# Two transformer blocks with Fourier mixing, attention and squared-ReLU MLPs

A Trainium2 kernel in Tile, and a series of changes to it. Each change is traced through the code, then its result is given.

The kernel keeps a 256-token, 2048-wide activation in `xT` and runs a Fourier-mixing block and an attention block, each followed by a squared-ReLU MLP. Weights stream from HBM as [P, 2, 512] units in the order of the list `units`; `take` hands them out in that order, and `prepare` splits a slot's unit into high and low parts for the matmuls. `run_slots` walks the list `slots`: at slot j it prepares up to slot j + 2 (one less before the matmuls of a slot in `evac_first`), issues that slot's matmuls, evacuates PSUM in `post`, then runs the functions that `late` holds for that slot. Modulation units that are not taken before the slots start ride in `sl.pre`, and `mod_end` turns their sums into columns of `gg`, `A2` and `shz`. The framework derives semaphores from the order in which accesses are issued, so a reader must be issued after its writer.

## The inputs

The reference program's inputs, by name, type and shape:

~~~text
x: float32 [1, 256, 2048]
c: float32 [1, 2048]
ctx: float32 [1, 256, 2048]
c_ctx: float32 [2048]
w_mod: float32 [1, 2048, 12288]
b_mod: float32 [1, 12288]
norm_g: float32 [1, 4, 2048]
w_mlp_in: float32 [1, 2048, 8192]
w_mlp_out: float32 [1, 8192, 2048]
fnet_w_out: float32 [1, 2048, 2048]
hgrn_w_in: float32 [0, 2048, 10240]
hgrn_lb: float32 [1, 2, 2048]
hgrn_gnorm: float32 [0, 128]
hgrn_w_out: float32 [0, 2048, 2048]
diff_w_qkv: float32 [0, 2048, 6144]
diff_lambda: float32 [0, 4, 128]
diff_subln: float32 [0, 256]
diff_w_out: float32 [0, 2048, 2048]
g_attn_2: float32 [1, 2048]
w_in_2: float32 [1, 2048, 6152]
b_f_2: float32 [1, 8]
g_out_sb_2: float32 [1, 1024]
g_out_fox_2: float32 [1, 1024]
w_out_2: float32 [1, 2048, 2048]
g_mlp_2: float32 [1, 2048]
w_up_2: float32 [1, 2048, 8192]
w_down_2: float32 [1, 8192, 2048]
g_final_2: float32 [2048]
~~~

## The kernel

This version passes the check below. Parts that the changes do not touch are left out, as marked.

~~~python
from contextlib import ExitStack, contextmanager
import concourse.bass as bass
import concourse.tile as tile
from concourse import mybir
from concourse._compat import with_exitstack
F32 = mybir.dt.float32
F32R = mybir.dt.float32r
AF = mybir.ActivationFunctionType
ALU = mybir.AluOpType
AX = mybir.AxisListType
P = 128
D = 2048
T = 256
FF = 8192
NT = D // P
EPS = 1e-6
HD = 128
QSCALE = HD ** -0.5
RAW = 7
WFB = 7
SPLIT = 3
AHEAD = 2
SPACING = 6
WD = T + 2
V_C, V_BMOD, V_NG, V_GATTN, V_GMLP, V_GFIN, V_GOUT = 0, 1, 7, 11, 12, 13, 14
NVEC = 15
SH1, SC1, G1, SH2, SC2, G2 = range(6)
C_CS = 0
C_ID = 1024
C_NU = C_ID + 128
C_NONE = C_NU + 128
C_MSTR = C_NONE + 128
C_MNEG = C_MSTR + 384
C_SEL = C_MNEG + 384
C_BF = C_SEL + 20
NCST = C_BF + 1
class Slot:
    __slots__ = ("w", "pe", "pre", "post", "pre_split", "post_split", "keep")
    def __init__(self, w, pe, post=None):
        self.w, self.pe, self.post, self.pre, self.pre_split, self.post_split = w, pe, post, [], None, None
        self.keep = "spl"
@with_exitstack
def two_blocks(ctx: ExitStack, tc: tile.TileContext, xtok, vecs_in, cst_in, w8_in,
               wmod, wf, w1, w2, win, wout, wup, wdown, out):
    nc = tc.nc
    pool = lambda name, bufs=1, **kw: tc.tile_pool(name=name, bufs=bufs, reuse_waits="tile", **kw)
    const = ctx.enter_context(pool("const"))
    tmp = ctx.enter_context(pool("tmp"))
    rawp = ctx.enter_context(pool("raw", RAW))
    nc.scalar.preload_act_table_set("natural_log_exp_and_others")
    ph = {}
    @contextmanager
    def banks(n):
        with pool("psg", n, space=bass.MemoryType.PSUM) as g, pool("pss", 8 - n, space=bass.MemoryType.PSUM) as s:
            ph["g"], ph["s"] = g, s
            yield
    act, dve, pe = nc.scalar, nc.vector, nc.tensor
    copy = act.copy
    def tt(o, a, b, op):
        dve.tensor_tensor(o, a, b, op)
    def stt(o, a, s, b, op0, op1):
        dve.scalar_tensor_tensor(o, a, s, b, op0, op1)
    def pt(o, a, b, op):
        nc.gpsimd.tensor_tensor(o, a, b, op)
    def mm(o, l, r, start, stop):
        pe.matmul(o, l, r, start=start, stop=stop)
    def t256(tag="t", bufs=5):
        return tmp.tile([P, T], F32, tag=tag, name=tag, bufs=bufs)
    def gps():
        return ph["g"].tile([P, 512], F32, tag="g", name="g")
    def sps():
        return ph["s"].tile([P, 512], F32, tag="s", name="s")
    f32 = lambda ap: ap.bitcast(F32)
    order = ctx.enter_context(ExitStack())
    order.enter_context(tc.manual_schedule(engines={mybir.EngineType.PE}))
    vec = const.tile([P, NVEC, 16], F32, name="vec")
    nc.sync.dma_start(vec, vecs_in)
    xT = const.tile([P, NT, T], F32, name="xT")
    yacc = const.tile([P, NT, T], F32, name="yacc")
    eps = const.tile([P, 1], F32, name="eps")
    ones = const.tile([P, P], F32, name="ones")
    one = const.tile([P, 1], F32, name="one")
    dve.memset(eps, EPS)
    dve.memset(ones, 1.0 / D)
    dve.memset(one, 1.0)
    shz = const.tile([P, 16, 2], F32, name="shz")
    dve.memset(shz, 0.0)
    cst_h = {}
    C = lambda c0, n, p=P: cst_h[0][0:p, c0 - 1024:c0 - 1024 + n]
    mods = const.tile([P, 6, 16], F32, name="mods")
    A1 = const.tile([P, 16], F32, name="A1")
    A2 = const.tile([P, 16], F32, name="A2")
    gg = const.tile([P, 2, 16], F32, name="gg")
    units = []
    state = {"dma": 0}
    raws = {}
    room = {"raw": RAW, "wf": WFB}
    def feed():
        while state["dma"] < len(units) and room[units[state["dma"]][0]]:
            ring, ap = units[state["dma"]]
            room[ring] -= 1
            r = (rawp if ring == "raw" else ph["wf"]).tile([P, 2, 512], F32, tag=ring, name=ring)
            nc.sync.dma_start(r, ap)
            raws.setdefault(ring, []).append(r)
            state["dma"] += 1
    def take(ring="raw"):
        return raws[ring].pop(0)
    def taken(ring="raw"):
        room[ring] += 1
        feed()
    s_c = const.tile([P, 16], F32, name="s_c")
    def silu():
        c = vec[:, V_C]
        act.activation(s_c, c, AF.Exp, scale=-1.0)
        dve.tensor_scalar_add(s_c, s_c, 1.0)
        dve.reciprocal(s_c, s_c)
        tt(s_c, s_c, c, ALU.mult)
    sbc = const.tile([P, D], F32, name="sbc")
    macc = const.tile([P, 6, 16, 2], F32, name="macc")
    def spread(ident):
        for i in range(4):
            ps = gps()
            for k in range(4):
                mm(ps[:, k * P:(k + 1) * P], s_c[:, 4 * i + k:4 * i + k + 1].to_broadcast([P, P]), ident, True, True)
            copy(sbc[:, i * 512:(i + 1) * 512], ps)
    def mod_units(v, cg):
        return [wmod[v, 4 * cg + i // 2, i % 2] for i in range(8)]
    def mod_part(v, cg, i, raw):
        f, h = 4 * cg + i // 2, i % 2
        r = raw.rearrange("p a b -> p (a b)")
        dve.scalar_tensor_tensor(r, r, 1.0, sbc[:, h * 1024:(h + 1) * 1024], ALU.mult, ALU.mult,
                                 accum_out=macc[:, v, f, h:h + 1])
    def mod_end(v, cg, fs=range(4)):
        sl = slice(4 * cg + fs[0], 4 * cg + fs[-1] + 1)
        o = mods[:, v, sl]
        tt(o, macc[:, v, sl, 0], macc[:, v, sl, 1], ALU.add)
        tt(o, o, vec[:, V_BMOD + v, sl], ALU.add)
        if v in (SC1, SC2):
            stt((A1 if v == SC1 else A2)[:, sl], o, 1.0, vec[:, V_NG + (0 if v == SC1 else 2), sl], ALU.add, ALU.mult)
        elif v == SH1:
            dve.tensor_scalar_mul(o, o, float(T))
        elif v == SH2:
            dve.tensor_copy(shz[:, sl, 0], o)
        elif v in (G1, G2):
            j = 0 if v == G1 else 1
            tt(gg[:, j, sl], o, vec[:, V_NG + 1 + 2 * j, sl], ALU.mult)
    def newton(r, m, y0, w):
        stt(w, m, EPS, y0, ALU.add, ALU.mult)
        stt(w, w, -0.5, y0, ALU.mult, ALU.mult)
        stt(r, w, 1.5, y0, ALU.add, ALU.mult)
    def rstd(m, r, shape, tag):
        y0 = tmp.tile(shape, F32, tag=tag + "y", name="y0", bufs=1)
        w = tmp.tile(shape, F32, tag=tag + "w", name="w", bufs=1)
        act.activation(w, m, AF.Ln, bias=eps)
        act.activation(y0, w, AF.Exp, scale=-0.5)
        newton(r, m, y0, w)
    def sum_sq(ss, src, first):
        if first:
            act.square(ss, src)
        else:
            q = t256("sq", 3)
            act.square(q, src)
            tt(ss, ss, q, ALU.add)
    def rb_of(ss):
        ps = sps()
        mm(ps[:, 0:T], ones, ss, True, True)
        r = t256("rb", 2)
        rstd(ps[:, 0:T], r, [P, T], "rb")
        return r
    def xx_tile():
        return ph["act"].tile([P, 2 * WD], F32R, tag="act", name="act")
    def split_scaled(x, g):
        o = xx_tile()
        act.activation(o[:, 0:T], x, AF.Copy, scale=g)
        stt(o[:, T:512], x, g, f32(o[:, 0:T]), ALU.mult, ALU.subtract)
        return o
    def split_act(x, alloc):
        o = alloc()
        copy(o[:, 0:T], x)
        tt(o[:, T:512], x, f32(o[:, 0:T]), ALU.subtract)
        return o
# ... lines 182 to 184 left out
    cur = {"j": 0}
    def after(n, fn):
        late.setdefault(cur["j"] + n, []).append(fn)
    def mm_wide(ps, hi, lo, x, start, stop):
        if stop:
            mm(ps[:, 0:T], lo, x[:, 0:T], False, False)
        mm(ps, hi, x[:, 0:512], start, stop)
        if not stop:
            mm(ps[:, 0:T], lo, x[:, 0:T], False, False)
    def joined(ps, p=P):
        t = t256()[0:p]
        copy(t, ps[0:p, T:512])
        tt(t, ps[0:p, 0:T], t, ALU.add)
        return t
    def fan(w, mgs, ks, get_x, evac, kind="w", wd=512):
        made = []
        for mg in mgs:
            ps = {}
            prs = [(ks[i], ks[i + 1]) for i in range(0, len(ks), 2)]
            for i, pr in enumerate(prs):
                def run(hi, lo, mg=mg, ps=ps, pr=pr, first=(i == 0), last=(i == len(prs) - 1)):
                    if first:
                        for m in range(4 if kind == "w" else 2):
                            ps[m] = gps()
                    if kind == "w":
                        for m in range(4):
                            o = ps[m][:, 0:wd]
                            c = slice(m * P, m * P + P)
                            for kk in range(2):
                                x = get_x(pr[kk])
                                if wd == 512:
                                    mm_wide(ps[m], hi[:, kk, c], lo[:, kk, c], x, first and kk == 0, last and kk == 1)
                                    continue
                                mm(o, hi[:, kk, c], x[:, 0:wd], first and kk == 0, False)
                                mm(o, hi[:, kk, c], x[:, wd:2 * wd], False, False)
                                mm(o, lo[:, kk, c], x[:, 0:wd], False, last and kk == 1)
                    else:
                        for m in range(2):
                            o = ps[m]
                            for kk in range(2):
                                x = get_x(pr[kk])
                                xh = x[:, m * P:m * P + P]
                                mm(o, xh, hi[:, kk], first and kk == 0, False)
                                mm(o, x[:, T + m * P:T + m * P + P], hi[:, kk], False, False)
                                mm(o, xh, lo[:, kk], False, last and kk == 1)
                post = None
                if i == len(prs) - 1:
                    def post(mg=mg, ps=ps):
                        rest = [evac(mg, m, ps[m]) for m in range(4 if kind == "w" else 2)]
                        pending.extend(fn for fn in rest if fn is not None)
                assert pr[0] % 2 == 0 and pr[1] == pr[0] + 1
                made.append(Slot(w[mg, pr[0] // 2], run, post))
        slots.extend(made)
        return made
    def fan_halves(w, mg, ks, get_x, whole, first_half, second_half):
        ps, kept = {}, []
        prs = [(ks[i], ks[i + 1]) for i in range(0, len(ks), 2)]
        halved = lambda ap, h: ap[:, 0:512].rearrange("p (s t) -> p s t", s=2)[:, :, h * P:h * P + P]
        def rest():
            for m in range(4):
                ps2 = gps()[:, 0:T]
                for n, (pr, hi) in enumerate(kept):
                    for kk in range(2):
                        mm(ps2.rearrange("p (s t) -> p s t", s=2), hi[:, kk, m * P:m * P + P],
                           halved(get_x(pr[kk]), 1), n + kk == 0, n == len(kept) - 1 and kk == 1)
                second_half(m, ps2)
        for i, pr in enumerate(prs):
            def run(hi, lo, i=i, pr=pr):
                last = i == len(prs) - 1
                for m in range(4):
                    c = slice(m * P, m * P + P)
                    if i == 0:
                        ps[m] = gps()
                    for kk in range(2):
                        x = get_x(pr[kk])
                        if i < whole:
                            mm(ps[m], hi[:, kk, c], x[:, 0:512], i + kk == 0, False)
                        else:
                            mm(halved(ps[m], 0), hi[:, kk, c], halved(x, 0), False, False)
                        mm(ps[m][:, 0:T], lo[:, kk, c], x[:, 0:T], False, last and kk == 1)
                if i >= whole:
                    kept.append((pr, hi))
                if last:
                    first_half(ps)
                    rest()
            made = Slot(w[mg, pr[0] // 2], run)
            if i >= whole:
                made.keep = "fin"
            slots.append(made)
    spl = {}
    pending = []
    def settle():
        while pending:
            pending.pop(0)()
    def prepare(j):
        sl = slots[j]
        for ap, fn in sl.pre:
            fn(take())
            taken()
        if sl.pre_split:
            sl.pre_split()
        raw = take()
        hi = ph[sl.keep].tile([P, 2, 512], F32R, tag="hi", name="hi")
        lo = ph["spl"].tile([P, 2, 512], F32R, tag="lo", name="lo")
        copy(hi, raw)
        tt(lo, raw, f32(hi), ALU.subtract)
        spl[j] = (hi, lo)
        taken()
        if sl.post_split:
            sl.post_split()
    prepared = [0]
    def prepare_to(n):
        while prepared[0] < min(len(slots), n):
            prepare(prepared[0])
            prepared[0] += 1
    def run_slots(upto, step=None):
        while cur["j"] < upto:
            j = cur["j"]
            post, early = slots[j].post, j in evac_first
            prepare_to(j + AHEAD + (0 if early else 1))
            settle()
            slots[j].pe(*spl.pop(j))
            if post:
                post()
                if j in closing:
                    settle()
                elif early:
                    prepare_to(j + AHEAD + 1)
            for fn in late.pop(j, []):
                fn()
            if step is not None:
                step()
            cur["j"] = j + 1
        settle()
    XX = {}
    uu = {}
    raw_u = lambda l: [("raw", ap) for ap in l]
    phases = [mod_units(SC1, cg) + mod_units(SH1, cg) for cg in range(4)]
    halves = [mod_units(SC1, 3)[4 * h:4 * h + 4] + mod_units(SH1, 3)[4 * h:4 * h + 4] for h in range(2)]
    for ms, gs in ((phases[0], (0, 1)), (phases[1], (2, 3)), (phases[2] + halves[0], (4, 5, 6)), (halves[1], (7,))):
        units.extend(raw_u(ms))
        units.extend(("wf", wf[mg, g]) for mg in range(4) for g in gs)
    units.extend(raw_u(mod_units(G1, 0) + mod_units(SC2, 0) + mod_units(SH2, 0)))
    upre_h = {}
    ss_h = {}
    rb_h = {}
    ub = const.tile([P, 64], F32, name="ub")
    def upre(i):
        if i >= 16:
            return upre_h["up"][:, i - 16]
        if i // 2 not in upre_h:
            upre_h[i // 2] = ph["act"].tile([P, 2 * WD], F32, tag="act", name="act")
        return upre_h[i // 2][:, (i % 2) * T:(i % 2) * T + T]
    def ev_sweep0(mg, m, ps):
        i = 4 * mg + m
        copy(upre(i), ps[:, 0:T])
        dve.tensor_copy(ub[:, i:i + 1], ps[:, T:T + 1])
    def ev_sweep1(mg, m, ps):
        i = 4 * mg + m
        u, t = upre(i), t256()
        copy(t, ps[:, 0:T])
        tt(ub[:, i:i + 1], ps[:, T:T + 1], ub[:, i:i + 1], ALU.add)
        return lambda: pt(u, u, t, ALU.add)
    def u_scale(i):
        pt(upre(i), upre(i), rb_h["mlpa"], ALU.mult)
    def put_uu(idx, t):
        o = uu_alloc[0]()
        act.square(o[:, 0:T], t)
        u = t256()
        tt(u, t, t, ALU.mult)
        tt(o[:, T:512], u, f32(o[:, 0:T]), ALU.subtract)
        uu[idx] = o
    uu_alloc = [xx_tile]
    def ev_sweep3(mg, m, ps):
        i = 4 * mg + m
        t = t256()
        stt(t, ps[:, 0:T], ub[:, i:i + 1], upre(i), ALU.add, ALU.add)
        def relu():
            act.activation(t, t, AF.Relu)
        def rest():
            o = uu[i % 16] = xx_tile()
            act.square(o[:, 0:T], t)
            pt(t, t, t, ALU.mult)
            after(0, lambda: (pt if m == 3 else tt)(o[:, T:512], t, f32(o[:, 0:T]), ALU.subtract))
        pending.append(relu)
        return rest
    def ev_up(mg, m, ps):
        t = joined(ps)
        stt(t, t, 0.0, rb_h["mlpb"], ALU.max, ALU.mult)
        return lambda: put_uu((4 * mg + m) % 16, t)
    def last_sq(key, src, i):
        if i < 12:
            sum_sq(ss_h[key], src, i == 0)
            return
        if i == 12:
            ss_h[key + "p"] = sps()
            mm(ss_h[key + "p"][:, 0:T], ones, ss_h[key], True, False)
        q = t256("sq", 3)
        act.square(q, src)
        mm(ss_h[key + "p"][:, 0:T], ones, q, False, i == 15)
    def ev_y(q):
        def ev(mg, m, ps):
            i = 4 * mg + m
            if q == 0:
                copy(yacc[:, i], ps[:, T:512])
            elif i < 12 or q < 3:
                tt(yacc[:, i], ps[:, T:512], yacc[:, i], ALU.add)
            tt(yacc[:, i], ps[:, 0:T], yacc[:, i], ALU.add)
            if q == 3:
                def rest():
                    last_sq("y", yacc[:, i], i)
                    scale = lambda: act.activation(yacc[:, i], yacc[:, i], AF.Copy, scale=gg[:, 1, i:i + 1])
                    if i < 12:
                        scale()
                    else:
                        late_y.append(scale)
                return rest
        return ev
    late_y = []
    def ev_x(q):
        def ev(mg, m, ps):
            i = 4 * mg + m
            tt(xT[:, i], ps[:, T:512], xT[:, i], ALU.add)
            tt(xT[:, i], ps[:, 0:T], xT[:, i], ALU.add)
            if q == 3:
                def rest():
                    sum_sq(ss_h["x4"], xT[:, i], i == 0)
                    fin_scale(i, slice(0, T))
                return rest
        return ev
    get_xx = lambda k: XX[k]
    get_uu = lambda k: uu[k % 16]
    for sw in range(3):
        fan(w1, range(16), list(range(4 * sw, 4 * sw + 4)), get_xx, ev_sweep1 if sw else ev_sweep0, wd=WD)
    n_sw = len(slots)
    for q in range(4):
        fan(w1, range(4 * q, 4 * q + 4), list(range(12, 16)), get_xx, ev_sweep3, wd=T)
        evac_first.update(len(slots) - 1 - 2 * i for i in range(4))
        fan(w2, range(4 - q // 3), list(range(16 * q, 16 * q + 16)), get_uu, ev_y(q))
    fan(w2, [3], list(range(48, 64)), get_uu, ev_y(3), wd=T)
    evac_first.add(len(slots) - 1)
    closing.add(len(slots) - 1)
    n_a = len(slots)
    def ride(where, v, cg):
        for i, (j0, ap) in enumerate(zip(where, mod_units(v, cg))):
            def fn(raw, i=i):
                mod_part(v, cg, i, raw)
                if i == 7:
                    after(1, lambda: mod_end(v, cg))
            slots[j0].pre.append((ap, fn))
    for cg in range(1, 4):
        at = list(range(1, 25)) if cg == 1 else [32 * cg - 32 + j for j in range(27) if j % 9 != 8]
        for n, v in enumerate((G1, SC2, SH2)):
            ride(at[8 * n:8 * n + 8], v, cg)
    for cg in range(4):
        j = n_sw + 40 * cg + 12
        ride(range(j, j + 24, 3), G2, cg)
    def x1(n):
        t = t256()
        stt(t, yacc[:, n], gg[:, 0, n:n + 1], rb_h["y1"], ALU.mult, ALU.mult)
        pt(xT[:, n], xT[:, n], t, ALU.add)
    def ss_add(ss, src, k):
        if k == 0:
            act.square(ss, src)
        else:
            q = t256("sq", 3)
            act.square(q, src)
            pt(ss, ss, q, ALU.add)
    def x_raw(k):
        o = XX[k] = xx_tile()
        a = A2[:, k:k + 1]
        act.activation(o[:, 0:T], xT[:, k], AF.Copy, scale=a)
        stt(o[:, WD:WD + T], xT[:, k], a, f32(o[:, 0:T]), ALU.mult, ALU.subtract)
    def x_raw0(k):
        o, t = xx_tile(), t256()
        act.activation(t, xT[:, k], AF.Copy, scale=A2[:, k:k + 1])
        copy(o[:, 0:T], t)
        pt(o[:, WD:WD + T], t, f32(o[:, 0:T]), ALU.subtract)
        XX[k] = o
    def x_shift(k):
        o = XX[k]
        copy(o[:, T:WD], shz[:, k])
        tt(o[:, WD + T:], shz[:, k], f32(o[:, T:WD]), ALU.subtract)
    scaled = {}
    def x_scaled(k):
        scaled[k] = t256()
        stt(scaled[k], xT[:, k], A2[:, k:k + 1], rb_h["mlpa"], ALU.mult, ALU.mult)
    def x_full(k):
        t, o = scaled.pop(k), xx_tile()
        b = mods[:, SH2, k:k + 1]
        act.activation(o[:, 0:T], t, AF.Identity, bias=b)
        stt(o[:, T:512], t, b, f32(o[:, 0:T]), ALU.add, ALU.subtract)
        XX[k] = o
# ... lines 478 to 480 left out
    def ev_v(g):
        def ev(mg, m, ps):
            if m == 0:
                qkv["v", g] = atp_h[0].tile([P, 2, 512], F32, tag="v", name="v", bufs=2)
            act.activation(qkv["v", g][:, m], ps, AF.Copy, scale=rc_h[0][:, m:m + 1])
        return ev
    def ev_qk(which, g):
        def ev(mg, m, ps):
            if m == 0:
                c0 = 8 * (g % 2) + (0 if which == "q" else 4)
                qkv[which, g] = yacc[:, c0:c0 + 4]
            stt(qkv[which, g][:, m], joined(ps), QSCALE if which == "q" else 1.0, rb_h["attn"], ALU.mult, ALU.mult)
        return ev
    lg = {}
    def logit_run(i):
        def run(hi, lo):
            if i == 0:
                lg["ps"] = gps()
            h8, l8 = (w.rearrange("p a (b m) -> p (a b) m", m=P) for w in (hi, lo))
            for k in range(8):
                x = XX[8 * i + k]
                mm_wide(lg["ps"], h8[:, k], l8[:, k], x, i == 0 and k == 0, i == 1 and k == 7)
        return run
    def logit_end():
        f = joined(lg["ps"])
        cc = atp_h[0].tile([P, T], F32R, name="cc")
        lr = lg["l"], lg["r"] = sbc[:, 0:T], sbc[:, T:512]
        c = f32(cc)
        tt(f, f, rb_h["attn"], ALU.mult)
        dve.tensor_scalar_add(f, f, C(C_BF, 1))
        stt(c, f, -1.0, f, ALU.mult, ALU.min)
        act.activation(c, c, AF.Exp)
        act.activation(c, c, AF.Ln, bias=1.0)
        stt(f, f, 0.0, c, ALU.min, ALU.subtract)
        dve.tensor_tensor_scan(lr[0], lg["one"], f, 0.0, ALU.mult, ALU.add)
        copy(cc, lr[0])
        tt(f, lr[0], c, ALU.subtract)
        for i in range(2):
            dve.tensor_scalar_mul(lr[i], c, C(C_SEL + 2 * i, 1))
            stt(lr[i], f, C(C_SEL + 2 * i + 1, 1), lr[i], ALU.mult, ALU.add)
    gsl, gk = {}, {}
    g0 = len(slots)
    for g in range(4):
        base = (g // 2) * 6 + (g % 2)
        fan(win, [base], list(range(16)), get_xx, ev_qk("q", g))
        fan(win, [base + 2], list(range(16)), get_xx, ev_qk("k", g))
        gk[g] = len(slots)
        fan(win, [base + 4], list(range(16)), get_xx, ev_v(g), kind="x")
        gsl[g] = len(slots)
        if g == 1:
            for i in range(2):
                slots.append(Slot(w8_in[i], logit_run(i), logit_end if i else None))
    mix = {}
    get_mix = lambda k: mix[k]
    def ev_o(mg, m, ps):
        i = 4 * mg + m
        tt(xT[:, i], ps[:, T:512], xT[:, i], ALU.add)
        tt(xT[:, i], ps[:, 0:T], xT[:, i], ALU.add)
    XXb = {}
    get_xxb = lambda k: XXb[k]
    fan(wout, range(4), list(range(12)), get_mix, ev_o)
    n_o1 = len(slots)
    fan(wout, range(4), list(range(12, 16)), get_mix, ev_o)
    n_o2 = len(slots)
    for q in range(4):
        fan(wup, range(4 * q, 4 * q + 4), list(range(16)), get_xxb, ev_up)
        fan(wdown, range(4 - q // 3), list(range(16 * q, 16 * q + 16)), get_uu, ev_x(q))
    fin = {}
    th = [slice(0, P), slice(P, T)]
    def fin_half(ps):
        order.close()
        order.enter_context(tc.manual_schedule())
        fin["r"] = t256("rb", 2)
        for h in range(2):
            fin["q", h] = [t256(), t256()]
            for o in (h * P, T + h * P):
                for m in range(4):
                    x = xT[:, 12 + m, th[h]]
                    tt(x, ps[m][:, o:o + P], x, ALU.add)
                    if h == 0 and o:
                        fin_sq(m, 0)
        for i in range(12, 16):
            fin_scale(i, th[0])
    def fin_sq(m, h):
        act.square(fin["q", h][m // 2][:, (m % 2) * P:(m % 2) * P + P], xT[:, 12 + m, th[h]])
    def fin_rest(m, ps):
        x = xT[:, 12 + m, th[1]]
        for i in range(2):
            tt(x, ps[:, i * P:i * P + P], x, ALU.add)
# ... lines 570 to 580 left out
    def fin_norm(h):
        c, r = th[h], fin["r"]
        ps = sps()
        o = ps[:, 0:P]
        mm(o, ones, ss_h["x4"][:, c], True, False)
        for m in range(4):
            mm(o, ones, fin["q", h][m // 2][:, (m % 2) * P:(m % 2) * P + P], False, m == 3)
        rstd(o, r[:, c], [P, P], "rb")
        if h == 1:
            fin_scale(15, c)
    def fin_out(h, tiles):
        c, r = th[h], fin["r"]
        for i in tiles:
            x = xT[:, i:i + 2, c]
            (pt if i % 6 == 4 else tt)(x, x, r[:, c].unsqueeze(1).to_broadcast([P, 2, P]), ALU.mult)
            if i % 4 == 2:
                nc.sync.dma_start(out[:, i - 2:i + 2, c], xT[:, i - 2:i + 2, c])
    def fin_scale(i, c):
        act.activation(xT[:, i, c], xT[:, i, c], AF.Copy, scale=vec[:, V_GFIN, i:i + 1])
    fan_halves(wdown, 3, list(range(48, 64)), get_uu, 1, fin_half, fin_rest)
    n_b = len(slots)
    for sl in slots:
        units.extend(("raw", ap) for ap, _ in sl.pre)
        units.append(("raw", sl.w))
    def pe_sq(ps, src, i):
        q = t256("sq", 3)
        act.square(q, src)
        mm(ps, ones, q, i == 0, i == 15)
    def at_slot(j, fn):
        late.setdefault(j, []).append(fn)
    with ExitStack() as bank_ctx:
        bank_ctx.enter_context(banks(6))
        with pool("pre") as prep, pool("wf", WFB) as wfp:
            ph["wf"] = wfp
            xt = prep.tile([P, 2, D], F32, name="xt")
            idn = prep.tile([P, P], F32, name="idn")
            csd = prep.tile([P, 2, 512], F32, name="csd")
            half = prep.tile([P, 2, T], F32, name="half")
            PQ = prep.tile([P, NT, T], F32, name="PQ")
            Z = prep.tile([P, 10, 512], F32R, name="Z")
            zs = lambda g: (0, 2, 4, 6, 0, 2, 8, 4)[g]
            nc.sync.dma_start(idn, cst_in[:, C_ID:C_ID + P])
            nc.sync.dma_start(xt[:, 0], xtok[:, 0])
# ... lines 624 to 628 left out
            msq = tmp.tile([P, 2], F32, name="msq")
            rx = tmp.tile([P, 2], F32, name="rx")
            for h in range(2):
                act.activation(PQ[:, 8 * h:8 * h + 8].rearrange("p a b -> p (a b)"), xt[:, h], AF.Square,
                               scale=D ** -0.5, accum_out=msq[:, h:h + 1])
            rstd(msq, rx, [P, 2], "c")
            copy(half[:, :, 0:129], csd[:, :, 0:129])
            copy(half[:, :, 129:T], csd[:, :, T + 1:T + 128])
            for n in range(0, NT, 2):
                ps = gps()
                for i in range(4):
                    pe.transpose(ps[:, i * P:(i + 1) * P], xt[:, i % 2, (n + i // 2) * P:(n + i // 2 + 1) * P], idn)
                copy(xT[:, n:n + 2].rearrange("p a t -> p (a t)"), ps)
            for h in range(2):
                dve.tensor_scalar_mul(xt[:, h], xt[:, h], rx[:, h:h + 1])
            def seq_dft(n):
                ps = gps()
                for h in range(2):
                    mm(ps[:, 0:T], xt[:, h, n * P:(n + 1) * P], half[:, h], h == 0, h == 1)
                copy(PQ[:, n], ps[:, 0:T])
            def group_dft(gs):
# ... lines 650 to 652 left out
                for g in gs:
# ... lines 654 to 661 left out
                    for h in range(2):
                        ps = pss2[h]
                        ab = prep.tile([P, T], F32, tag="ab", name="ab", bufs=2)
# ... lines 665 to 672 left out
            def f_split(prs, mg):
                for pr in prs:
                    w = take("wf")
                    hi = wfp.tile([P, 2, 512], F32R, tag="fhi", name="fhi", bufs=4)
                    lo = wfp.tile([P, 2, 512], F32R, tag="flo", name="flo", bufs=4)
                    copy(hi, w)
                    tt(lo, w, f32(hi), ALU.subtract)
                    wsp[pr, mg] = hi, lo
                    taken("wf")
            def fnet_out(prs, mgs, split=True, mid=None):
                for mg in mgs:
                    if split:
                        f_split(prs, mg)
                for mg in mgs:
# ... lines 687 to 699 left out
                    for m in range(4):
# ... lines 701 to 705 left out
                        else:
                            t = t256()
                            copy(t, ps[m][:, 0:T])
                            pt(yacc[:, j], yacc[:, j], t, ALU.add)
            def mod(v, cg, i):
                mod_part(v, cg, i, take())
                taken()
            def sh_sc(cg, i):
                mod((SC1, SH1)[i // 8], cg, i % 8)
                if i % 8 == 7:
                    mod_end((SC1, SH1)[i // 8], cg)
            for i in range(16):
                sh_sc(0, i)
                seq_dft(i)
            group_dft([0, 1])
            for cg in range(1, 3):
                prs = [2 * cg - 2, 2 * cg - 1]
                fnet_out(prs, [0, 1])
                for i in range(16):
                    sh_sc(cg, i)
                    if i in (3, 7):
                        fnet_out(prs, [2 + i // 4])
                group_dft([2 * cg, 2 * cg + 1])
            def half_mods(h):
                for n in range(8):
                    v = (SC1, SH1)[n // 4]
                    mod(v, 3, 4 * h + n % 4)
                    if n % 4 == 3:
                        mod_end(v, 3, range(2 * h, 2 * h + 2))
            half_mods(0)
            group_dft([6])
            fnet_out([4, 5, 6], [0])
            fnet_out([4, 5, 6], [1])
            half_mods(1)
            fnet_out([4, 5, 6], [2])
            fnet_out([4, 5, 6], [3], mid=lambda: group_dft([7]))
            y_ps = sps()
            def y_sq(mg):
                for n in range(4 * mg, 4 * mg + 4):
                    pe_sq(y_ps[:, 0:T], yacc[:, n], n)
            mod_a = lambda i: mod((G1, SC2, SH2)[i // 8], 0, i % 8)
            for mg in range(3):
                f_split([7], mg)
            for i in range(8):
                mod_a(i)
                if i == 2:
                    f_split([7], 3)
                if i >= 4:
                    fnet_out([7], [i - 4], False)
                    if i > 4:
                        y_sq(i - 5)
        splp, actp, late_ctx = (ctx.enter_context(c) for c in (pool("spl", SPLIT), pool("act", 24), ExitStack()))
        ph["spl"], ph["act"] = splp, actp
        with pool("upre") as up:
            upre_h["up"] = up.tile([P, 48, T], F32, name="upre")
            ss1 = t256("ss", 2)
            mod_end(G1, 0)
            for i in range(8, 24):
                mod_a(i)
                if i == 8:
                    y_sq(3)
                if i == 15:
                    mod_end(SC2, 0)
                if i == 17:
                    rb_h["y1"] = t256("rb", 2)
                    rstd(y_ps[:, 0:T], rb_h["y1"], [P, T], "rb")
                if i == 18:
                    for k in range(4):
                        x1(k)
                if i == 20:
                    for k in range(4):
                        x_raw0(k)
                if i == 23:
                    for k in range(4):
                        ss_add(ss1, xT[:, k], k)
            for i in range(2):
                prepare(i)
            prepared[0] = 2
            mod_end(SH2, 0)
            for k in range(4):
                x_shift(k)
            order.close()
            order.enter_context(tc.manual_schedule())
            def mlpa_norm():
                rb_h["mlpa"] = rb_of(ss1)
            for cg in range(1, 4):
                b = 32 * cg - 32
                for n in range(4):
                    k = 4 * cg + n
                    at_slot(b + 10 + n, lambda k=k: x1(k))
                    at_slot(b + 11 + n, lambda k=k: ss_add(ss1, xT[:, k], k))
                    if cg < 3:
                        at_slot(b + 19 + n, lambda k=k: x_raw(k))
                        at_slot(b + 27, lambda k=k: x_shift(k))
                    else:
                        at_slot(b + 26 + n, lambda k=k: x_scaled(k))
                        at_slot(b + 27 + n, lambda k=k: x_full(k))
            at_slot(64 + 16, mlpa_norm)
            for n in range(16):
                at_slot(64 + 17 + n if n < 14 else 94, lambda n=n: u_scale(n))
                for q in range(1, 4):
                    at_slot(n_sw + 40 * q - 30 + n, lambda i=16 * q + n: u_scale(i))
            ss_h["y"] = t256("ss", 2)
            run_slots(n_a)
        bank_ctx.close()
    ext = late_ctx.enter_context(pool("ext", 8))
    ext_tile = lambda: ext.tile([P, 512], F32R, tag="ext", name="ext")
    with banks(5), pool("attn") as atp:
        atp_h[0] = atp
        cst_h[0] = atp.tile([P, NCST - 1024], F32, name="cst")
        nc.gpsimd.dma_start(cst_h[0], cst_in[:, 1024:])
        nu = atp.tile([P, 2 * P], F32R, name="nu")
        onesr = atp.tile([P, P], F32R, name="onesr")
        copy(onesr, ones)
        copy(nu, C(C_NU, 2 * P))
        lg["one"] = one.to_broadcast([P, T])
        rb = t256("rb", 2)
        rstd(ss_h["yp"][:, 0:T], rb, [P, T], "rb")
        for fn in late_y:
            fn()
        def x2_scale(k):
            y = yacc[:, k:k + 2]
            tt(y, y, rb.unsqueeze(1).to_broadcast([P, 2, T]), ALU.mult)
        def x2_add(k, op):
            op(xT[:, k:k + 2], xT[:, k:k + 2], yacc[:, k:k + 2], ALU.add)
        def x2_split(k):
            for n in (k, k + 1):
                XX[n] = split_scaled(xT[:, n], vec[:, V_GATTN, n:n + 1])
        def x2_sq(k):
            act.square(yacc[:, k:k + 2], xT[:, k:k + 2])
            if k:
                pt(yacc[:, 0:2], yacc[:, 0:2], yacc[:, k:k + 2], ALU.add)
        def norms():
            prepare_to(cur["j"] + AHEAD + 2)
            rb_h["attn"] = t256("rb", 2)
            ps = sps()
            for i in range(2):
                mm(ps[:, 0:T], ones, yacc[:, i], i == 0, i == 1)
            for h in range(2):
                for i in range(2):
                    mm(ps[:, 256 + h:257 + h], yacc[:, i, h * P:(h + 1) * P], ones[:, 0:1], i == 0, i == 1)
            rstd(ps[:, 0:T], rb_h["attn"], [P, T], "rb")
            rc_h[0] = const.tile([P, 2], F32, name="rcol")
            rstd(ps[:, 256:258], rc_h[0], [P, 2], "c")
        x2_scale(0)
        x2_add(0, tt)
        x2_split(0)
        x2_scale(2)
        x2_add(2, tt)
        x2_sq(0)
        for k in range(2, 16, 2):
            def more(k=k):
                if k < 14:
                    x2_scale(k + 2)
                    x2_add(k + 2, pt)
                x2_split(k)
            slots[g0 + k // 2].pre_split = more
            slots[g0 + k // 2].post_split = lambda k=k: x2_sq(k)
        at_slot(g0 + 6, norms)
        def free_order():
            order.close()
            order.enter_context(tc.manual_schedule(engines={mybir.EngineType.PE}))
        at_slot(g0 + 6, free_order)
        def at384(tag, bufs=2):
            return atp.tile([P, 384], F32, tag=tag, name=tag, bufs=bufs)
        def sb_head(g, hh):
# ... lines 872 to 875 left out
            z = at384("z")
            copy(z, ps[:, 0:384])
            yield
            e = at384("e")
            stt(e, z, -1.0, z, ALU.mult, ALU.min)
            act.activation(e, e, AF.Exp)
            act.activation(e, e, AF.Ln, bias=1.0)
            yield
            nl, nh = (atp.tile([P, 384], F32R, tag=n, name=n, bufs=1) for n in ("nl", "nh"))
            nk = sbc[:, 1024:1408]
            stt(nk, z, 0.0, e, ALU.max, ALU.add)
            tt(nk, nk, C(C_MSTR, 384), ALU.mult)
            copy(nh, nk)
            tt(nl, nk, f32(nh), ALU.subtract)
            stt(z, z, 0.0, e, ALU.min, ALU.subtract)
            yield
            yield
# ... lines 893 to 903 left out
        def fox_head(g, hh):
            h = 4 * (g - 2) + hh
            q, k = qkv["q", g][:, hh], qkv["k", g][:, hh]
            L = atp.tile([P, T], F32R, tag="L", name="L", bufs=1)
            R = atp.tile([P, T], F32R, tag="R", name="R", bufs=1)
# ... lines 909 to 919 left out
            mx = atp.tile([P, 4], F32, tag="mx", name="mx", bufs=3)
# ... lines 921 to 938 left out
        def tail(g, hh, a):
# ... lines 940 to 947 left out
            o = atp.tile([P, T], F32, tag="o", name="o", bufs=2)
            sl, sh = (atp.tile([P, T], F32R, tag=n, name=n, bufs=1) for n in ("osl", "osh"))
# ... lines 950 to 959 left out
            y0 = atp.tile([P, T], F32, tag="hy", name="hy", bufs=2)
# ... lines 961 to 974 left out
        def step():
            since[0] += 1
            if waiting and len(running) < 3 and since[0] >= SPACING:
                g, h = waiting[0]
                if cur["j"] >= gk[g] and (g < 2 or "l" in lg):
# ... lines 980 to 992 left out
    def x3(k):
        XXb[k] = split_scaled(xT[:, k], vec[:, V_GMLP, k:k + 1])
        ss_add(ss3, xT[:, k], k)
    def norm3():
        rb_h["mlpb"] = rb_of(ss3)
# ... lines 998 to 1003 left out
    def uu_tile():
        alt[0] += 1
        return ext_tile() if alt[0] % 2 == 0 else xx_tile()
# ... lines 1007 to 1010 left out
def _unit_layout(w):
    K, M = w.shape
    return w.reshape(K // 256, 2, P, M // 512, 512).transpose(3, 0, 2, 1, 4)
# ... lines 1014 to 1033 left out
def kernel(**inputs):
# ... lines 1035 to 1065 left out
    args = [nc.dram_tensor(k, v.shape, mybir.dt.from_np(v.dtype), kind="ExternalInput").ap()
            for k, v in arrays.items()]
    args.append(nc.dram_tensor("out", (P, 16, T), F32, kind="ExternalOutput").ap())
# ... lines 1069 to 1074 left out
~~~

## The check

Each version is built for the chip and then run in the instruction-level simulator with its race detector on. The run must end, and the outputs must be finite and agree with the reference within bounds. A version can fail by a data race (a PSUM bank conflict among them), a semaphore race, a deadlock, NaN or inf, wrong values, a read of memory that it has not written, or a refusal by the build. The simulator fills memory that was never written with NaN and refuses most reads of bytes that still belong to an earlier tile. Tile gives a tile its slot at its first write; tiles of one tag take their slots in the order in which the code first writes them, while other ready work may be reordered; a deadlock over slots is found when the kernel is built.

## Change 1, to the kernel above

~~~diff
--- before.py
+++ after.py
@@ -414,8 +414,8 @@
         return ev
     get_xx = lambda k: XX[k]
     get_uu = lambda k: uu[k % 16]
-    for sw in range(3):
-        fan(w1, range(16), list(range(4 * sw, 4 * sw + 4)), get_xx, ev_sweep1 if sw else ev_sweep0, wd=WD)
+    for k0, k1 in ((0, 2), (2, 4), (4, 8), (8, 12)):
+        fan(w1, range(16), list(range(k0, k1)), get_xx, ev_sweep1 if k0 else ev_sweep0, wd=WD)
     n_sw = len(slots)
     for q in range(4):
         fan(w1, range(4 * q, 4 * q + 4), list(range(12, 16)), get_xx, ev_sweep3, wd=T)
~~~

The first w1 sweep over k 0 to 3 is split into two sweeps of two k each, the later one evacuated through `ev_sweep1`. Two things are to be checked: whether each slot-numbered `ride` and `at_slot` still meets the slot whose `XX` tiles it serves, and whether the "t" tiles held by `pending` adds stay within five buffers once every one of these slots evacuates.

The four fans append 16, 16, 32 and 32 slots: k 0 and 1 use slots 0 to 15, k 2 and 3 slots 16 to 31, k 4 to 7 start at 32 and k 8 to 11 at 64, so `n_sw` stays 96. For `cg == 1`, unit 7 of `G1`, `SC2` and `SH2` rides on slots 8, 16 and 24. `prepare` runs two slots ahead and `after(1, ...)` adds one, so `mod_end` falls at slots 7, 15 and 23. `x1` starts at 10, `x_raw` at 19, `x_shift` is at 27, and slot 32 is the first reader of `XX[4]`. The numbering holds.

In slots 16 to 31 each `post` calls `ev_sweep1` four times: four "t" tiles are written and four `pt` adds enter `pending`. The next slot calls `settle()` before its own `post`, so those adds are issued before four more tiles are written. In slots 0 to 31 only `x1`, at 10 to 13, takes another "t", and there `ev_sweep0` takes none. From slot 32 the slots and late calls are those of the kernel above: evacuation falls on odd slots, and `x1` at 43, for one, is the fifth tile. Five buffers suffice.

Verdict: it passes the check.

Result: the version passed the check.

## Change 2, on top of change 1

~~~diff
--- before.py
+++ after.py
@@ -64,8 +64,10 @@
         nc.gpsimd.tensor_tensor(o, a, b, op)
     def mm(o, l, r, start, stop):
         pe.matmul(o, l, r, start=start, stop=stop)
+    def twd():
+        return tmp.tile([P, WD], F32, tag="t", name="t", bufs=5)
     def t256(tag="t", bufs=5):
-        return tmp.tile([P, T], F32, tag=tag, name=tag, bufs=bufs)
+        return tmp.tile([P, WD], F32, tag=tag, name=tag, bufs=bufs)[:, 0:T]
     def gps():
         return ph["g"].tile([P, 512], F32, tag="g", name="g")
     def sps():
@@ -324,26 +326,28 @@
     for ms, gs in ((phases[0], (0, 1)), (phases[1], (2, 3)), (phases[2] + halves[0], (4, 5, 6)), (halves[1], (7,))):
         units.extend(raw_u(ms))
         units.extend(("wf", wf[mg, g]) for mg in range(4) for g in gs)
-    units.extend(raw_u(mod_units(G1, 0) + mod_units(SC2, 0) + mod_units(SH2, 0)))
+    mods_a, mods_b = (sum((mod_units(v, 0)[4 * h:4 * h + 4] for v in (G1, SC2, SH2)), []) for h in range(2))
+    units.extend(raw_u(mods_a))
     upre_h = {}
     ss_h = {}
     rb_h = {}
-    ub = const.tile([P, 64], F32, name="ub")
-    def upre(i):
+    def upre(i, n=T):
         if i >= 16:
-            return upre_h["up"][:, i - 16]
+            return upre_h["up"][:, i - 16, 0:n]
         if i // 2 not in upre_h:
             upre_h[i // 2] = ph["act"].tile([P, 2 * WD], F32, tag="act", name="act")
-        return upre_h[i // 2][:, (i % 2) * T:(i % 2) * T + T]
+        return upre_h[i // 2][:, (i % 2) * WD:(i % 2) * WD + n]
     def ev_sweep0(mg, m, ps):
         i = 4 * mg + m
-        copy(upre(i), ps[:, 0:T])
-        dve.tensor_copy(ub[:, i:i + 1], ps[:, T:T + 1])
+        copy(upre(i, WD), ps[:, 0:WD])
     def ev_sweep1(mg, m, ps):
         i = 4 * mg + m
-        u, t = upre(i), t256()
-        copy(t, ps[:, 0:T])
-        tt(ub[:, i:i + 1], ps[:, T:T + 1], ub[:, i:i + 1], ALU.add)
+        u = upre(i, WD)
+        if m == 3 and cur["j"] < 32:
+            tt(u, ps[:, 0:WD], u, ALU.add)
+            return None
+        t = twd()
+        copy(t, ps[:, 0:WD])
         return lambda: pt(u, u, t, ALU.add)
     def u_scale(i):
         pt(upre(i), upre(i), rb_h["mlpa"], ALU.mult)
@@ -358,7 +362,7 @@
     def ev_sweep3(mg, m, ps):
         i = 4 * mg + m
         t = t256()
-        stt(t, ps[:, 0:T], ub[:, i:i + 1], upre(i), ALU.add, ALU.add)
+        stt(t, ps[:, 0:T], upre(i, WD)[:, T:T + 1], upre(i), ALU.add, ALU.add)
         def relu():
             act.activation(t, t, AF.Relu)
         def rest():
@@ -433,7 +437,7 @@
                     after(1, lambda: mod_end(v, cg))
             slots[j0].pre.append((ap, fn))
     for cg in range(1, 4):
-        at = list(range(1, 25)) if cg == 1 else [32 * cg - 32 + j for j in range(27) if j % 9 != 8]
+        at = list(range(6, 30)) if cg == 1 else [32 * cg - 32 + j for j in range(27) if j % 9 != 8]
         for n, v in enumerate((G1, SC2, SH2)):
             ride(at[8 * n:8 * n + 8], v, cg)
     for cg in range(4):
@@ -599,7 +603,14 @@
         act.activation(xT[:, i, c], xT[:, i, c], AF.Copy, scale=vec[:, V_GFIN, i:i + 1])
     fan_halves(wdown, 3, list(range(48, 64)), get_uu, 1, fin_half, fin_rest)
     n_b = len(slots)
-    for sl in slots:
+    units.extend(raw_u(mods_b[:4] + [slots[0].w] + mods_b[4:7] + [slots[1].w] + mods_b[7:8]))
+    for j in range(4):
+        def fn(raw, j=j):
+            mod_part(SH2, 0, 4 + j, raw)
+            if j == 3:
+                mod_end(SH2, 0, [2, 3])
+        slots[2 + j].pre.append((mods_b[8 + j], fn))
+    for sl in slots[2:]:
         units.extend(("raw", ap) for ap, _ in sl.pre)
         units.append(("raw", sl.w))
     def pe_sq(ps, src, i):
@@ -743,7 +754,8 @@
             def y_sq(mg):
                 for n in range(4 * mg, 4 * mg + 4):
                     pe_sq(y_ps[:, 0:T], yacc[:, n], n)
-            mod_a = lambda i: mod((G1, SC2, SH2)[i // 8], 0, i % 8)
+            mod_a = lambda i: mod((G1, SC2, SH2)[i // 4], 0, i % 4)
+            mod_b = lambda i: mod((G1, SC2, SH2)[i // 4], 0, 4 + i % 4)
             for mg in range(3):
                 f_split([7], mg)
             for i in range(8):
@@ -757,39 +769,43 @@
         splp, actp, late_ctx = (ctx.enter_context(c) for c in (pool("spl", SPLIT), pool("act", 24), ExitStack()))
         ph["spl"], ph["act"] = splp, actp
         with pool("upre") as up:
-            upre_h["up"] = up.tile([P, 48, T], F32, name="upre")
+            upre_h["up"] = up.tile([P, 48, WD], F32, name="upre")
             ss1 = t256("ss", 2)
-            mod_end(G1, 0)
-            for i in range(8, 24):
+            y_sq(3)
+            mod_end(G1, 0, [0, 1])
+            mod_end(SC2, 0, [0, 1])
+            for i in range(8, 12):
                 mod_a(i)
-                if i == 8:
-                    y_sq(3)
-                if i == 15:
-                    mod_end(SC2, 0)
-                if i == 17:
-                    rb_h["y1"] = t256("rb", 2)
-                    rstd(y_ps[:, 0:T], rb_h["y1"], [P, T], "rb")
-                if i == 18:
-                    for k in range(4):
-                        x1(k)
-                if i == 20:
-                    for k in range(4):
-                        x_raw0(k)
-                if i == 23:
-                    for k in range(4):
-                        ss_add(ss1, xT[:, k], k)
-            for i in range(2):
-                prepare(i)
-            prepared[0] = 2
-            mod_end(SH2, 0)
-            for k in range(4):
-                x_shift(k)
+            mod_end(SH2, 0, [0, 1])
+            for i in range(4):
+                mod_b(i)
+            mod_end(G1, 0, [2, 3])
             order.close()
             order.enter_context(tc.manual_schedule())
+            rb_h["y1"] = t256("rb", 2)
+            rstd(y_ps[:, 0:T], rb_h["y1"], [P, T], "rb")
+            for k in range(2):
+                x1(k)
+            prepare_to(1)
+            mod_b(4)
+            mod_b(5)
+            for k in range(2):
+                x_raw0(k)
+                x_shift(k)
+            mod_b(6)
+            prepare_to(2)
+            mod_b(7)
+            mod_end(SC2, 0, [2, 3])
+            for k in range(2):
+                ss_add(ss1, xT[:, k], k)
+                at_slot(2 + k, lambda k=k: x1(2 + k))
+                at_slot(4 + k, lambda k=k: x_raw(2 + k))
+                at_slot(7 + k, lambda k=k: x_shift(2 + k))
+                at_slot(8 + k, lambda k=k: ss_add(ss1, xT[:, 2 + k], 2 + k))
             def mlpa_norm():
                 rb_h["mlpa"] = rb_of(ss1)
             for cg in range(1, 4):
-                b = 32 * cg - 32
+                b = 32 * cg - 32 + (3 if cg == 1 else 0)
                 for n in range(4):
                     k = 4 * cg + n
                     at_slot(b + 10 + n, lambda k=k: x1(k))
~~~

The bias column moves from `ub` into `WD`-wide `upre` tiles, and the first modulation units are halved and interleaved with the first slots. Two things are to be checked: whether the order in `units` equals the order of `take` calls by `mod_a`, `mod_b` and `prepare`, and whether every `mod_end` is issued before the `x1`, `x_raw` or `x_shift` that reads its columns.

`units` lists the twelve `mods_a`, then `mods_b[:4]`, `slots[0].w`, `mods_b[4:7]`, `slots[1].w` and `mods_b[7:8]`. The takers come as `mod_a(0)` to `mod_a(11)`, `mod_b(0)` to `mod_b(3)`, `prepare_to(1)`, `mod_b(4)` to `mod_b(6)`, `prepare_to(2)`, `mod_b(7)`. Slots 0 and 1 have no `pre`, because rides start at 6. Slots 2 to 5 carry `mods_b[8]` to `mods_b[11]`, listed before their `w`, as `prepare` takes them. The two orders agree unit for unit.

`G1` columns 0 to 3 are ended before `x1(0)`. `SC2` columns 0 and 1 are ended before `x_raw0`, and columns 2 and 3 before slot 0, with `x_raw(2)` at slot 4. `SH2` columns 0 and 1 are ended before `x_shift(0)`; columns 2 and 3 end in `prepare(5)`, during slot 3, ahead of `x_shift(2)` at 7.

For `cg == 1` the last units ride on 13, 21 and 29, so `mod_end` falls at 12, 20 and 28. With `b` equal to 3, `x1` starts at 13, `x_raw` at 22 and `x_shift` is at 30. Every reader follows its writer, and slot 32 finds `XX[4]` to `XX[7]` complete. `u_scale` still multiplies `upre(i)` in its first T columns alone, so the bias column stays unscaled, as `ub` was.

Verdict: it passes the check.

Result: the version passed the check.

## Change 3, on top of change 2

~~~diff
--- before.py
+++ after.py
@@ -538,13 +538,14 @@
     get_mix = lambda k: mix[k]
     def ev_o(mg, m, ps):
         i = 4 * mg + m
-        tt(xT[:, i], ps[:, T:512], xT[:, i], ALU.add)
+        if cur["j"] < n_o1:
+            tt(xT[:, i], ps[:, T:512], xT[:, i], ALU.add)
         tt(xT[:, i], ps[:, 0:T], xT[:, i], ALU.add)
     XXb = {}
     get_xxb = lambda k: XXb[k]
     fan(wout, range(4), list(range(12)), get_mix, ev_o)
     n_o1 = len(slots)
-    fan(wout, range(4), list(range(12, 16)), get_mix, ev_o)
+    fan(wout, range(4), list(range(12, 16)), get_mix, ev_o, wd=T)
     n_o2 = len(slots)
     for q in range(4):
         fan(wup, range(4 * q, 4 * q + 4), list(range(16)), get_xxb, ev_up)
@@ -805,7 +806,7 @@
             def mlpa_norm():
                 rb_h["mlpa"] = rb_of(ss1)
             for cg in range(1, 4):
-                b = 32 * cg - 32 + (3 if cg == 1 else 0)
+                b = 32 * cg - 32
                 for n in range(4):
                     k = 4 * cg + n
                     at_slot(b + 10 + n, lambda k=k: x1(k))
~~~

The last `wout` fan runs with `wd=T`, `ev_o` adds the upper PSUM half only before `n_o1`, and the late calls for `cg == 1` move three slots earlier. Two things are to be checked: whether `cur["j"] < n_o1` holds exactly for evacuations whose matmuls wrote `ps[:, T:512]`, and whether `gg`, `A2` and `shz` columns 4 to 7 are written before `x1`, `x_raw` and `x_shift` read them.

`post` calls `ev_o` while `cur["j"]` is the slot just run. The first `wout` fan ends at slot `n_o1 - 1`, and its `mm_wide` fills all 512 columns; the second fan starts at `n_o1` and writes only `ps[:, 0:T]`. The condition therefore selects exactly the evacuations whose upper half was written.

For `cg == 1` the rides stand on slots 6 to 29, as in the version it starts from, so `G1` uses 6 to 13. `prepare(13)` runs during slot 11 and `after(1, ...)` puts `mod_end(G1, 1)` into `late[12]`. That call is the only writer of `gg[:, 0, 4:8]`, and `gg` has no memset. With `b` equal to 0, `x1(4)` is issued at slot 10, and its `stt` reads `gg[:, 0, 4:5]`, which nothing has written.

`SC2` has the same fault: `x_raw(4)` reads `A2` at slot 19 and `mod_end` is at 20. `x_shift` at 27 precedes the `shz` write at 28 but would read the memset zeros. Slot 10 comes first, so the unwritten `gg` column is what the simulator meets.

Verdict: it reads memory that it has not written, or goes out of bounds.

Result: the version read memory that it had not written, or went out of bounds.

~~~text
RuntimeError: Attempt to read data for sbuf tensor gg_82 (id: 16) accessed memory that's uninitialized
~~~

## Change 4, on top of change 2

~~~diff
--- before.py
+++ after.py
@@ -342,7 +342,7 @@
         copy(upre(i, WD), ps[:, 0:WD])
     def ev_sweep1(mg, m, ps):
         i = 4 * mg + m
-        u = upre(i, WD)
+        u, t = upre(i, WD), twd()
         if m == 3 and cur["j"] < 32:
             tt(u, ps[:, 0:WD], u, ALU.add)
             return None
@@ -603,7 +603,7 @@
         act.activation(xT[:, i, c], xT[:, i, c], AF.Copy, scale=vec[:, V_GFIN, i:i + 1])
     fan_halves(wdown, 3, list(range(48, 64)), get_uu, 1, fin_half, fin_rest)
     n_b = len(slots)
-    units.extend(raw_u(mods_b[:4] + [slots[0].w] + mods_b[4:7] + [slots[1].w] + mods_b[7:8]))
+    units.extend(raw_u(mods_b[:4] + [slots[0].w] + mods_b[4:8] + [slots[1].w]))
     for j in range(4):
         def fn(raw, j=j):
             mod_part(SH2, 0, 4 + j, raw)
~~~

`ev_sweep1` calls `twd()` once more, before its early return, and the second slot's weight moves behind all of `mods_b[4:8]` in `units`. Two things are to be checked: whether a "t" tile that is never written leaves the five-buffer ring usable, and whether `prepare` of slot 1 and `mod_b(7)` each `take` the unit meant for them.

In slots 16 to 31, `ev_sweep1` with `m == 3` now calls `twd()`, adds PSUM straight into `u` and returns None. No instruction writes that tile, and a tile gets its slot at its first write, so it holds none of the five buffers. Every other call makes one such tile too, because the later `t = twd()` replaces it before the `copy`. Three written "t" tiles per slot wait in `pending`, and `settle()` in the next slot issues their adds. The ring stays usable.

After `slots[0].w`, `units` now holds `mods_b[4]` to `mods_b[7]` and then `slots[1].w`. The takers after `prepare_to(1)` are `mod_b(4)`, `mod_b(5)`, `mod_b(6)`, `prepare_to(2)`, `mod_b(7)`. The fourth take, by `prepare(1)`, receives `mods_b[7]`, and the fifth, by `mod_b(7)`, receives `slots[1].w`. Every raw tile is [P, 2, 512], so nothing refuses the exchange.

Slot 1 multiplies `XX[0]` and `XX[1]` by modulation weights, which spoils `upre(4)` to `upre(7)`. `mod_b(7)` sums `w1` data into `macc[:, SC2, 3, 1]`, so `mod_end` gives a wrong `A2[:, 3:4]`, which `x_raw(3)` uses. All values are written and ordered, so the output is finite but wrong.

Verdict: it gives wrong values.

Result: the version gave wrong values.

~~~text
output 0 (1, 256, 2048): relative error 1.097e-01 (under 2e-2 is asked for); farthest at (0, 155, 1910): -1.4982073307037354 for -0.5627575516700745
~~~

## Change 5, to the kernel above

~~~diff
--- before.py
+++ after.py
@@ -433,7 +433,7 @@
                     after(1, lambda: mod_end(v, cg))
             slots[j0].pre.append((ap, fn))
     for cg in range(1, 4):
-        at = list(range(1, 25)) if cg == 1 else [32 * cg - 32 + j for j in range(27) if j % 9 != 8]
+        at = list(range(6, 30)) if cg == 1 else [32 * cg - 32 + j for j in range(27) if j % 9 != 8]
         for n, v in enumerate((G1, SC2, SH2)):
             ride(at[8 * n:8 * n + 8], v, cg)
     for cg in range(4):
~~~

The 24 modulation units for group `cg == 1` ride on slots 6 to 29 instead of 1 to 24. Two things are to be checked: whether `mod_end` for `G1`, `SC2` and `SH2` is issued before the `x1`, `x_raw` and `x_shift` calls that read its columns, and whether `units`, built from `sl.pre`, still follows the order in which `prepare` takes tiles.

The list `at` gives slots 6 to 13 to `G1`, 14 to 21 to `SC2` and 22 to 29 to `SH2`. `run_slots` at slot j calls `prepare_to(j + 3)`, so `prepare(13)` runs during slot 11, and `after(1, ...)` stores `mod_end(G1, 1)` in `late[12]`. The readers keep their slots: `b` is 0, so `x1(4)` is issued at slot 10 and `x1(5)` at 11. `gg[:, 0, 4:8]` has one writer, that `mod_end`, and `gg` is never memset. The `stt` of `x1(4)` thus reads a column of `gg` that nothing has written.

Two later readers are also early. `x_raw(4)` at 19 reads `A2` before `mod_end(SC2, 1)` at 20. `x_shift` at 27 reads `shz` before 28, where it finds only memset zeros. Slot 10 precedes both, so `gg` is met first.

`units` is built from the finished `slots`, with each `sl.pre` ahead of `sl.w`, and `prepare` takes in that same order, so the stream itself stays aligned. The unwritten `gg` column decides.

Verdict: it reads memory that it has not written, or goes out of bounds.

Result: the version read memory that it had not written, or went out of bounds.

~~~text
RuntimeError: Attempt to read data for sbuf tensor gg_82 (id: 16) accessed memory that's uninitialized
~~~

## Change 6, on top of change 2

~~~diff
--- before.py
+++ after.py
@@ -538,13 +538,14 @@
     get_mix = lambda k: mix[k]
     def ev_o(mg, m, ps):
         i = 4 * mg + m
-        tt(xT[:, i], ps[:, T:512], xT[:, i], ALU.add)
+        if cur["j"] < n_o1:
+            tt(xT[:, i], ps[:, T:512], xT[:, i], ALU.add)
         tt(xT[:, i], ps[:, 0:T], xT[:, i], ALU.add)
     XXb = {}
     get_xxb = lambda k: XXb[k]
     fan(wout, range(4), list(range(12)), get_mix, ev_o)
     n_o1 = len(slots)
-    fan(wout, range(4), list(range(12, 16)), get_mix, ev_o)
+    fan(wout, range(4), list(range(12, 16)), get_mix, ev_o, wd=T)
     n_o2 = len(slots)
     for q in range(4):
         fan(wup, range(4 * q, 4 * q + 4), list(range(16)), get_xxb, ev_up)
@@ -863,8 +864,9 @@
             rstd(ps[:, 0:T], rb_h["attn"], [P, T], "rb")
             rc_h[0] = const.tile([P, 2], F32, name="rcol")
             rstd(ps[:, 256:258], rc_h[0], [P, 2], "c")
-        x2_scale(0)
-        x2_add(0, tt)
+        for n in range(2):
+            tt(yacc[:, n], yacc[:, n], rb, ALU.mult)
+            tt(xT[:, n], xT[:, n], yacc[:, n], ALU.add)
         x2_split(0)
         x2_scale(2)
         x2_add(2, tt)
~~~

The last `wout` fan uses `wd=T` with a conditional upper-half add in `ev_o`, and the first two `yacc` columns are scaled and added singly. Two things are to be checked: whether `cur["j"] < n_o1` selects exactly the evacuations whose matmuls wrote `ps[:, T:512]`, and whether `xT[:, 0]` and `xT[:, 1]` hold the same sums before `x2_split(0)` and `x2_sq(0)` read them.

`fan` gives the k 0 to 11 part of `wout` six slots per `mg`, the last of them `n_o1 - 1`; the k 12 to 15 part has two per `mg`, from `n_o1` on. `post` calls `ev_o` directly, before `cur["j"]` is advanced, so `cur["j"] < n_o1` is true exactly for the first part. There `mm_wide` writes all 512 columns. With `wd=T` the three products, high by `x[:, 0:T]`, high by `x[:, T:512]` and low by `x[:, 0:T]`, all accumulate in `ps[:, 0:T]`. These are the terms `mm_wide` forms from the same columns, so the remaining add of `ps[:, 0:T]` brings the whole sum.

`x2_scale(0)` multiplied `yacc[:, 0:2]` by `rb` repeated twice, and `x2_add(0, tt)` added both columns to `xT`. The loop does the same elementwise products and sums for n 0 and then 1, with `tt` on the same engine. All four instructions are issued before `x2_split(0)` and `x2_sq(0)`, so the tracked dependences on `xT[:, 0]` and `xT[:, 1]` make both readers wait. They read the same values.

Verdict: it passes the check.

Result: the version passed the check.

## Change 7, to the kernel above

~~~diff
--- before.py
+++ after.py
@@ -540,7 +540,7 @@
     get_xxb = lambda k: XXb[k]
     fan(wout, range(4), list(range(12)), get_mix, ev_o)
     n_o1 = len(slots)
-    fan(wout, range(4), list(range(12, 16)), get_mix, ev_o)
+    fan(wout, range(4), list(range(12, 16)), get_mix, ev_o, wd=T)
     n_o2 = len(slots)
     for q in range(4):
         fan(wup, range(4 * q, 4 * q + 4), list(range(16)), get_xxb, ev_up)
~~~

The second `wout` fan, over k 12 to 15, now passes `wd=T`, so all its products go to `ps[:, 0:T]`. Two things are to be checked: whether everything `ev_o` reads from `ps` for that fan has been written by its matmuls, and whether the `mix` tiles hold their high and low parts at the columns that `x[:, 0:wd]` and `x[:, wd:2 * wd]` name.

With `wd=T`, `run` takes `o = ps[m][:, 0:wd]` and issues its three products per k into those 256 columns only. `ps[m]` is a fresh [P, 512] tile from `gps()`, so no matmul of this fan writes its columns 256 to 511. `ev_o` is unchanged: its first line, `tt(xT[:, i], ps[:, T:512], xT[:, i], ALU.add)`, reads exactly those columns. The first such read comes at slot `n_o1 + 1`, for `mg` 0 and m 0.

A [P, 512] F32 tile fills one of the eight PSUM banks, and the first `wout` fan alone filled sixteen such tiles through `mm_wide`. The bytes of the new tile's upper half therefore still belong to an earlier tile, and the simulator refuses the read. A chip would be harmed too: the Trainium skill's page "PSUM — Partial Sum Buffer" states that a starting matmul clears status bits and leaves unwritten bytes as they were, so stale sums would enter `xT`.

The `mix` columns are sound: `mm_wide` uses `x[:, 0:T]` as the high part and the rest of `x[:, 0:512]` as the low part, the columns that `wd` and `2 * wd` name. The unwritten upper half decides.

Verdict: it reads memory that it has not written, or goes out of bounds.

Result: the version read memory that it had not written, or went out of bounds.

~~~text
RuntimeError: Attempt to read data for psum tensor g_14724 (id: 554) accessed memory that's potentially conflicting with
  - g_14386 (line 70, id: 545)
~~~
